# A change to a kernel

A Trainium2 kernel in raw Bass for eight cores. Each change is traced through the code before it is run; then its result is given, and at the end why.

## The inputs

From the reference program:

~~~python
D_MODEL = 1024
BATCH = 8
SEQ = 2048
DEPTH = 1
DEC_BATCH = 16
DEC_SEQ = 64
PAST_LEN = 1024
CHUNK = 64
N_HEADS = 16
HEAD_DIM = 64
ATTN_DIM = N_HEADS * HEAD_DIM
CONV_DIM = 1024
CONV_WIDTH = 3
D_FF = 2816
Q_BLOCK = 128
N_MOD = 9
EPS = 1e-6
OFF_Q = 0
OFF_K = OFF_Q + ATTN_DIM
OFF_V = OFF_K + ATTN_DIM
OFF_F = OFF_V + ATTN_DIM
OFF_B = OFF_F + N_HEADS
OFF_C = OFF_B + CONV_DIM
OFF_X = OFF_C + CONV_DIM
OFF_GA = OFF_X + CONV_DIM
OFF_GC = OFF_GA + ATTN_DIM
IN_COLS = OFF_GC + CONV_DIM
MIX_DIM = ATTN_DIM
kernel_name = "fox_shortconv_macaron_adaln_stream"
def setup_inputs(seed: int = 0) -> dict:
    key = jax.random.key(seed)
    ks = jax.random.split(key, 24)
    f32 = jnp.float32
    nrm = lambda k, s, sc: jax.random.normal(k, s, f32) * sc
    gain = lambda k, s: 1.0 + 0.05 * jax.random.normal(k, s, f32)
    return {
        "x_prompt": nrm(ks[0], (BATCH, SEQ, D_MODEL), 1.0),
        "x_sample": nrm(ks[1], (DEC_BATCH, DEC_SEQ, D_MODEL), 1.0),
        "cache_k": nrm(ks[2], (DEPTH, DEC_BATCH, N_HEADS, PAST_LEN, HEAD_DIM), 1.0),
        "cache_v": nrm(ks[3], (DEPTH, DEC_BATCH, N_HEADS, PAST_LEN, HEAD_DIM), 1.0),
        "cache_logf": jax.nn.log_sigmoid(2.5 + jax.random.normal(ks[4], (DEPTH, DEC_BATCH, N_HEADS, PAST_LEN), f32)),
        "state_conv": nrm(ks[5], (DEPTH, DEC_BATCH, CONV_WIDTH - 1, CONV_DIM), 1.0),
        "c_prompt": nrm(ks[6], (BATCH, D_MODEL), 1.0),
        "c_sample": nrm(ks[7], (DEC_BATCH, D_MODEL), 1.0),
        "w_ada": nrm(ks[8], (DEPTH, D_MODEL, N_MOD * D_MODEL), D_MODEL ** -0.5),
        "b_ada": nrm(ks[9], (DEPTH, N_MOD * D_MODEL), 0.02),
        "g_ffn1": gain(ks[10], (DEPTH, D_MODEL)),
        "w_ffn1_in": nrm(ks[11], (DEPTH, D_MODEL, 2 * D_FF), D_MODEL ** -0.5),
        "w_ffn1_out": nrm(ks[12], (DEPTH, D_FF, D_MODEL), D_FF ** -0.5),
        "g_mix": gain(ks[13], (DEPTH, D_MODEL)),
        "w_in": nrm(ks[14], (DEPTH, D_MODEL, IN_COLS), D_MODEL ** -0.5),
        "b_f": jax.random.uniform(ks[15], (DEPTH, N_HEADS), f32, 1.0, 4.0),
        "conv_w": nrm(ks[16], (DEPTH, CONV_WIDTH, CONV_DIM), CONV_WIDTH ** -0.5),
        "w_out": nrm(ks[17], (DEPTH, MIX_DIM, D_MODEL), MIX_DIM ** -0.5),
        "g_ffn2": gain(ks[18], (DEPTH, D_MODEL)),
        "w_ffn2_in": nrm(ks[19], (DEPTH, D_MODEL, 2 * D_FF), D_MODEL ** -0.5),
        "w_ffn2_out": nrm(ks[20], (DEPTH, D_FF, D_MODEL), D_FF ** -0.5),
        "g_final": gain(ks[21], (D_MODEL,)),
    }
~~~

## The kernel

This version passes the check below. Parts that the changes do not touch are left out, as marked.

~~~python
import struct
import numpy as np
import concourse.bass as bass
import concourse.mybir as mybir
from concourse.bass_utils import run_bass_kernel_spmd
from contextlib import ExitStack
F32 = mybir.dt.float32
BF16 = mybir.dt.bfloat16
AF = mybir.ActivationFunctionType
ALU = mybir.AluOpType
NCORES = 8
D = 1024
NT = 2176
# ... lines 14 to 16 left out
DFF = 2816
NJ = 22
# ... lines 19 to 26 left out
TBS = [(0, 512), (512, 512), (1024, 512), (1536, 512), (2048, 128)]
# ... lines 28 to 31 left out
def bfpair(v):
    hi = struct.unpack("<I", struct.pack("<f", v))[0] >> 16
# ... lines 34 to 45 left out
    def mark(self, key):
        self.count += self.step
        self.value[key] = self.count
        return self.h, self.step
    def at(self, key):
        return self.value[key]
class Lane:
# ... lines 53 to 56 left out
    def wait_ge(self, sig, key):
        if self.dry:
            return
        v = sig.at(key)
        if self.met.get(sig.name, 0) < v:
            self.met[sig.name] = v
            self.e.wait_ge(sig.h, v)
class Stub:
    def __getattr__(self, name):
        return lambda *a, **kw: self
# ... lines 67 to 73 stand in the diff
        self.add = add
        self.plan = []
        self.at = 0
        self.owner = {}
        self.freed = {}
        self.slot_of = {}
    def put(self, key, slot, n):
        self.plan.append((key, slot, n))
    def pump(self, upto=None):
        while self.at < (len(self.plan) if upto is None else upto):
            key, slot, n = self.plan[self.at]
            prev = self.owner.get(slot)
# ... lines 86 to 94 left out
def make_plan():
    plan = []
    def add(k, **kw):
        kw["k"] = k
        plan.append(kw)
# ... lines 100 to 144 left out
    emptied = {b: [] for b in range(8)}
    held = set()
    def stat_bank():
        b = 4 + cnt["stat"] % 4
        cnt["stat"] += 1
        assert b not in held
        return b
    nbank = {}
    summed = set()
    sqb_after = [None]
    sqf_after = {}
    sqs_after = {}
    tw_prev = {}
    def n_sq(p, tb, k, on="act", sqf=None):
        add("sq", p=p, tb=tb, i=k, on=on, after=sqb_after[0], sqf=sqf)
    def n_sum(p, tb, i):
        s = 0 if i == 0 else 1 + (i - 1) % 3
        add("sum", p=p, tb=tb, i=i, s=s, after=sqf_after.get(s), sqs=sqs_after.get(tb % 2))
        if i > 0:
            sqf_after[s] = ("add", p, tb, i)
# ... lines 165 to 173 stand in the diff
        else:
            sqb_after[0] = ("stat", p, tb)
    def n_mod(p, tb, i):
        t = cnt["tw"] % 2
        cnt["tw"] += 1
        add("mod", p=p, tb=tb, i=i, bank=nbank[tb], t=t, after=tw_prev.get(t))
# ... lines 180 to 232 stand in the diff
        last = kw.get("order", ALL)[-1]
        for q in range(6):
            ring.done((name, half, q), ("out", ph, last, 7))
# ... lines 236 to 246 left out
    for tb in (2, 3, 4):
# ... lines 248 to 255 left out
        bank = (4, 5, 6, 4)[q]
        add("ada_slice", q=q, bank=bank, free=list(emptied[bank]))
        emptied[bank] = [("dve", ("ada_slice", q))]
# ... lines 259 to 273 left out
        emptied[j] = [("act", ("silu", j))]
# ... lines 275 to 289 left out
    for tb in range(5):
# ... lines 291 to 304 left out
        bank = stat_bank()
        add("ada", kind=kind, bank=bank, free=list(emptied[bank]))
        emptied[bank] = [("dve", ("ada", kind))]
# ... lines 308 to 314 left out
        for tb in range(5):
# ... lines 316 to 340 left out
    def flush():
        while due:
            tick()
    stg_prev = {}
    def stage(c, tb, what):
# ... lines 346 to 352 left out
        prev = stg_prev.get(i)
        stg_prev[i] = (what, c, tb)
        return i, prev
    def proj_units(w, c, g, half, tb, evict, mark=None, last=False):
# ... lines 357 to 370 left out
    def k_units(c, tb):
        def evict(b):
            sg, prev = stage(c, tb, "ks")
# ... lines 374 to 376 left out
    def v_units(c, tg, last=False):
        tiles = list(range(tg * 4, min(17, tg * 4 + 4)))
        box = {}
        def evict():
            b = box["b"]
            sg, prev = stage(c, tg, "vs")
# ... lines 383 to 389 left out
        def u1():
            box["b"] = nxt_of("p", p_banks)
            add("vproj", c=c, tg=tg, tiles=tiles[0:2], bank=box["b"], free=list(emptied[box["b"]]),
                end=len(tiles) <= 2)
# ... lines 394 to 401 left out
    def q_units(c, tb, on_act=False):
# ... lines 403 to 417 left out
    def conv_units(c):
        units = []
        for tb in range(5):
# ... lines 421 to 430 left out
            def ev_g(b, tb=tb):
                add("cg_out", c=c, tb=tb, bank=b, first=(c, tb) not in attn_done,
                    prev=(c, tb - 1) if tb else (c - 1, 4))
# ... lines 434 to 441 left out
    def kv_units(c):
        units = []
        for tb in range(5):
            units += k_units(c, tb)
# ... lines 446 to 451 stand in the diff
    def new_step(c):
        n = step_no["n"]
        step_no["n"] += 1
# ... lines 455 to 457 left out
    def ob_next():
        x_ = rot["ob"] % 2
        rot["ob"] += 1
        return x_
# ... lines 462 to 466 left out
    def prompt_steps(c, qb, hh, obx):
# ... lines 468 to 470 left out
        for i in range(nt_):
            lo = max(i - 4 * qb, 0) * 128
            st = {}
            def S(i=i, lo=lo, st=st):
                n = st["n"] = new_step(c)
                st["b"] = nxt_of("s", S_BANKS)
                add("S", n=n, c=c, qb=qb, hh=hh, i=i, lo=lo, diag=i >= 4 * qb, bank=st["b"],
                    free=list(emptied[st["b"]]))
            def E(lo=lo, st=st):
                exp_of(st["n"], st, lo=lo, hi=512)
            def V(i=i, lo=lo, st=st):
                if i == 0:
                    box["o"] = nxt_of("o", O_BANKS)
                    box["free"] = list(emptied[box["o"]])
                add("V", n=st["n"], c=c, qb=qb, hh=hh, i=i, lo=lo, pt=st["pt"], bank=box["o"],
                    free=box["free"] if i == 0 else [])
                pt_after[st["pt"]] = ("V", st["n"])
                if i == nt_ - 1:
                    if hh == 0:
                        obx["x"] = ob_next()
# ... lines 491 to 497 stand in the diff
    def sample_steps(c, s, obx):
        steps = []
        box = {}
        for part in range(3):
            st = {}
            def S(part=part, st=st):
                n = st["n"] = new_step(c)
                st["b"] = nxt_of("s", S_BANKS)
                add("SS", n=n, c=c, s=s, part=part, bank=st["b"], free=list(emptied[st["b"]]))
# ... lines 507 to 509 left out
            def V(part=part, st=st):
# ... lines 511 to 513 left out
                add("SV", n=st["n"], c=c, s=s, part=part, pt=st["pt"], bank=box["o"],
                    free=box["free"] if part == 0 else [])
                pt_after[st["pt"]] = ("V", st["n"])
                if part == 2:
                    if s == 0:
                        obx["x"] = ob_next()
                    x_ = obx["x"]
# ... lines 521 to 526 left out
    def transpose_out(c, tb, x_, nt_):
        b = nxt_of("p", p_banks)
        add("tr", c=c, tb=tb, ob=x_, nt=nt_, bank=b, free=list(emptied[b]))
        ob_after[x_] = ("tr", c, tb)
        held.add(b)
        later(1, lambda: (gate_out(c, tb, b), held.discard(b)))
# ... lines 533 to 535 left out
        assert (c, tb) in ga_evicted, (c, tb)
        add("gate_out", c=c, tb=tb, bank=b, first=(c, tb) not in conv_done)
        attn_done.add((c, tb))
        emptied[b] = [("dve", ("go", c, tb))]
# ... lines 540 to 560 left out
        bank = nxt_of("p", p_banks)
# ... lines 562 to 586 left out
    modq.extend([lambda i=i: n_mod(1, 3, i) for i in range(8)])
# ... lines 588 to 601 left out
    for tb in (3, 4):
        run_mods(q_units(0, tb, True))
    add("const_rows", st=1)
    for tb in (0, 4):
# ... lines 606 to 612 left out
        for qb in range(4):
# ... lines 614 to 679 left out
        side_one()
    flush()
    add("conv_state")
# ... lines 683 to 689 stand in the diff
        for j in range(JB2):
            ffn_in("w2i", j, tb)
# ... lines 692 to 710 stand in the diff
def build_program():
    plan, slot_of, gates = make_plan()
    nc = bass.Bass("TRN2", target_bir_lowering=False)
    def din(name, shape):
        return nc.dram_tensor(name, list(shape), F32, kind="ExternalInput").ap()
    def dout(name, shape):
        return nc.dram_tensor(name, list(shape), F32, kind="ExternalOutput").ap()
# ... lines 718 to 727 left out
    w2i = din("w2i", [NJ * 128, 2048])
    w2o = din("w2o", [DFF, D])
# ... lines 730 to 743 left out
    with ExitStack() as ctx:
        def sb(name, shape, dt):
            return ctx.enter_context(nc.sbuf_tensor(name, list(shape), dt))
        RX = sb("RX", [128, XTOT], F32)
        H = sb("H", [128, 8, NT], BF16)
        RG = sb("RG", [128, 11 * NT], BF16)
        gv = RG[:, :].rearrange("p (j t) -> p j t", j=11)
# ... lines 751 to 756 left out
        ones_bf = sb("ones_bf", [128, 128], BF16)
# ... lines 758 to 762 left out
        TW = [sb("tw%d" % i, [128, 512], F32) for i in range(6)]
        WF = sb("WF", [128, 128], BF16)
        CF = sb("CF", [128, 24], F32)
        CSB = sb("CSB", [128, 24], BF16)
        CW = sb("CW", [128, 24], F32)
        CWH = sb("CWH", [128, 24], F32)
        SCT = sb("SCT", [128, 32], F32)
        CVO = sb("CVO", [128, 48], F32)
        BFt = sb("BFt", [16, 1], F32)
        FL = sb("FL", [16, 2], F32)
        REC = sb("REC", [128, 8], F32)
        PB = [ctx.enter_context(nc.psum_tensor("pb%d" % i, [128, 512], F32)) for i in range(8)]
        SQB = [SCR[:, i * 512:(i + 1) * 512] for i in range(8)]
        SQF = [SCR[:, i * 1024:(i + 1) * 1024].bitcast(F32) for i in range(4)]
        SQS = [TW[3 + i][:, 256:512].bitcast(BF16) for i in range(2)]
        SAB = [TW[3 + i][:, 0:256].bitcast(BF16) for i in range(2)]
        LNT = TW[2]
        ONESF = TW[5]
        T_C, T_CY, T_GC, T_M, T_A = TW[0], TW[1], TW[2], TW[3], TW[4]
        def xt(k, tb):
            n = TBS[tb][1]
            o = XOFF[tb] + k * n
            return RX[:, o:o + n]
        def xblock(tb):
            return slice(XOFF[tb], XOFF[tb] + 8 * TBS[tb][1])
# ... lines 788 to 828 left out
        derv = DER[:, :].rearrange("p (a k s) -> p a k s", a=5, s=3)
        g3v = G3[:, :].rearrange("p (a k s) -> p a k s", a=4, s=3)
        def mod_ap(kind, k, seq):
# ... lines 832 to 837 stand in the diff
        def weights_src(key):
            if key[0] == "w1i":
                return w1i[key[1] * 128:(key[1] + 1) * 128, :]
            if key[0] == "w2i":
                return w2i[key[1] * 128:(key[1] + 1) * 128, :]
# ... lines 843 to 866 left out
        pe_done = sem("pe_done")
        act_done = sem("act_done")
        dve_done = sem("dve_done")
        pool_done = sem("pool_done")
# ... lines 871 to 894 left out
        def tensor_program(pe):
            mm = pe.e.matmul
# ... lines 897 to 903 left out
            for t in plan:
                k = t["k"]
                if k == "stat":
                    p, tb, b = t["p"], t["tb"], t["bank"]
                    n = TBS[tb][1]
                    pe.wait_ge(pool_done, "ones")
                    bank_free(t)
                    if t["summed"]:
                        pe.wait_ge(pool_done, ("add", p, tb, 7))
                        ins = mm(PB[b][:, 0:n], lhsT=ones_bf[:], rhs=SQS[tb % 2][:, 0:n], start=True, stop=True)
                    else:
                        if t["on_vec"]:
# ... lines 916 to 925 stand in the diff
                    pe.wait_ge(ada_in[q], 0)
                    bank_free(t)
                    for i_, kind in enumerate((1, 0)):
                        v = ada_early(kind, q).rearrange("p (j k n) -> p j k n", j=2, k=8)
                        for j2 in range(2):
                            o = i_ * 6 + j2 * 3
                            for i in range(8):
                                ins = mm(PB[b][:, o:o + 3], lhsT=v[:, j2, i, :], rhs=CSB[:, i * 3:i * 3 + 3],
# ... lines 934 to 948 left out
                elif k == "first":
# ... lines 950 to 953 left out
                    for j in range(2):
                        v = wtile(("w1i", j))
                        for a in range(2):
                            ins = mm(PB[2 * a + j][:, 0:512], lhsT=v[:, a, i, :], rhs=H[:, i, 0:512],
                                     start=i == 0, stop=i == 7)
                    ins.then_inc(*pe_done.mark(("first", i)))
                elif k == "ffn":
                    tb, n_ = t["tb"], t["n"]
                    t0, n = TBS[tb]
# ... lines 963 to 969 stand in the diff
                            ins = mm(PB[b][:, 0:n], lhsT=v[:, a, i, :], rhs=H[:, i, t0:t0 + n],
                                     start=i == 0, stop=i == 7)
                        ins.then_inc(*pe_done.mark(("ffab"[0:2] + "ab"[a], n_)))
                elif k == "out":
                    ph, tb, mo, b = t["ph"], t["tb"], t["mo"], t["bank"]
                    t0, n = TBS[tb]
                    tiles = PH_TILES[ph]
                    for key in tiles:
# ... lines 978 to 989 stand in the diff
                    ins.then_inc(*pe_done.mark(("out", ph, tb, mo)))
                elif k == "proj":
                    c, tb, b = t["c"], t["tb"], t["bank"]
                    t0, n = TBS[tb]
# ... lines 994 to 997 left out
                    for i in range(4 * t["part"], 4 * t["part"] + 4):
                        ins = mm(PB[b][:, 0:n], lhsT=v[:, t["half"], i, :], rhs=H[:, i, t0:t0 + n],
# ... lines 1000 to 1025 left out
                elif k == "S":
                    c, qb, hh, i, lo, b = t["c"], t["qb"], t["hh"], t["i"], t["lo"], t["bank"]
# ... lines 1028 to 1030 left out
                    if c == 0:
                        pe.wait_ge(act_done, ("q", c, qb))
# ... lines 1033 to 1035 left out
                    else:
                        pe.wait_ge(dve_done, ("q", c, qb))
# ... lines 1038 to 1044 left out
                elif k == "V":
                    c, qb, hh, i, lo, b = t["c"], t["qb"], t["hh"], t["i"], t["lo"], t["bank"]
# ... lines 1047 to 1107 left out
        def scalar_program(act):
            actv = act.e.activation
            for t in plan:
                k = t["k"]
                if k == "csb":
                    act.wait_ge(c_in, 0)
                    actv(out=CSB[:], in_=CF[:], func=AF.Silu).then_inc(*act_done.mark("csb"))
                elif k == "sq":
# ... lines 1116 to 1123 left out
                    if t["after"] is not None:
                        act.wait_ge(pe_done, t["after"])
                    if t["sqf"] is not None:
                        act.wait_ge(pool_done, t["sqf"])
                    actv(out=SQB[i][:, 0:n], in_=xt(i, tb), func=AF.Square).then_inc(*act_done.mark(("sq", p, tb, i)))
                elif k == "sum":
                    p, tb, i = t["p"], t["tb"], t["i"]
                    n = TBS[tb][1]
                    act.wait_ge(dve_done, ("x", X_PH[p], tb, i))
                    if t["after"] is not None:
                        act.wait_ge(pool_done, t["after"])
                    actv(out=SQF[t["s"]][:, 0:n], in_=xt(i, tb), func=AF.Square).then_inc(
                        *act_done.mark(("sqf", p, tb, i)))
# ... lines 1137 to 1147 stand in the diff
                    t0 = TBS[tb][0]
                    act.wait_ge(dve_done, ("mod", p, tb, i))
                    for (lo, ln_, seq_) in segs(tb):
                        ins = actv(out=H[:, i, t0 + lo:t0 + lo + ln_], in_=TW[t["t"]][:, lo:lo + ln_], func=AF.Identity,
                                   bias=mod_ap(SH_OF[p], i, seq_), scale=1.0)
                    ins.then_inc(*act_done.mark(("mod", p, tb, i)))
                elif k == "first_out":
                    act.wait_ge(pe_done, ("first", 7))
                    for j in range(2):
                        actv(out=SAB[j][:, 0:512], in_=PB[j][:, 0:512], func=AF.Silu).then_inc(
                            *act_done.mark(("silu", j)))
                elif k == "ffn":
                    n = TBS[t["tb"]][1]
# ... lines 1161 to 1167 stand in the diff
                    n = TBS[tb][1]
                    if k == "k_out":
                        act.wait_ge(dve_done, ("k", c, tb))
                    else:
                        act.wait_ge(dve_done, ("v", c, tb))
                    act.wait_ge(x_spilled[1 if t["sg"][0] == "g" else 3], 0)
                    if t["prev"] is not None:
                        act.wait_ge(stg_out[t["sg"]], t["prev"])
                    actv(out=STG[t["sg"]][:, 0:n], in_=PB[b][:, 0:n], func=AF.Copy).then_inc(
# ... lines 1177 to 1188 left out
                elif k == "ga_out":
# ... lines 1190 to 1197 left out
                    actv(out=TA[:, t0:t0 + n], in_=PB[b][:, 0:n], func=AF.Tanh, scale=0.5).then_inc(
                        *act_done.mark(("ga", c, tb)))
                elif k == "cc_out":
# ... lines 1201 to 1203 left out
                    if t["prev"] is not None:
                        act.wait_ge(dve_done, ("cx", *t["prev"]))
                    actv(out=T_C[:, 0:n], in_=PB[b][:, 0:n], func=AF.Copy).then_inc(*act_done.mark(("cc", c, tb)))
                elif k == "cg_out":
# ... lines 1208 to 1210 left out
                    if t["prev"][0] >= 0:
                        act.wait_ge(dve_done, ("cm", *t["prev"]))
                    actv(out=T_GC[:, 0:n], in_=PB[b][:, 0:n], func=AF.Tanh, scale=0.5).then_inc(
                        *act_done.mark(("cg", c, tb)))
                elif k == "f_log":
# ... lines 1216 to 1221 left out
                    actv(out=FT2[:, 0:n], in_=FT1[:, 0:n], func=AF.Abs).then_inc(*act_done.mark(("f_abs", tb)))
                    act.wait_ge(act_done, ("f_abs", tb))
                    actv(out=FT2[:, 0:n], in_=FT2[:, 0:n], func=AF.Exp, scale=-1.0).then_inc(
                        *act_done.mark(("f_exp", tb)))
                    act.wait_ge(act_done, ("f_exp", tb))
                    actv(out=FT2[:, 0:n], in_=FT2[:, 0:n], func=AF.Ln, bias=1.0, scale=1.0).then_inc(
                        *act_done.mark(("f_ln", tb)))
                elif k == "exp":
                    lo, hi = t["lo"], t["hi"]
# ... lines 1231 to 1235 left out
        def vector_program(dve):
# ... lines 1237 to 1239 left out
            for t in plan:
# ... lines 1241 to 1251 left out
                elif k == "ada_slice":
# ... lines 1253 to 1260 left out
                    v.scalar_tensor_tensor(
                        out=DER[:, q * 6:q * 6 + 6], in0=MOD[:, 24 + q * 6:30 + q * 6], scalar=1.0,
                        in1=G3[:, q * 6:q * 6 + 6], op0=ALU.add, op1=ALU.mult).then_inc(
                        *dve_done.mark(("ada_slice", q)))
                elif k == "ada":
# ... lines 1266 to 1268 left out
                    ins = v.tensor_tensor(out=MOD[:, sl24], in0=PB[b][:, 0:24], in1=BADA[:, sl24], op=ALU.add)
                    if kind in ADA_OF:
# ... lines 1271 to 1273 left out
                        ins = v.scalar_tensor_tensor(
# ... lines 1275 to 1283 left out
                elif k == "mod":
                    p, tb, i, b = t["p"], t["tb"], t["i"], t["bank"]
                    x_ = xt(i, tb)
                    dve.wait_ge(act_done, ("rstd", p, tb))
                    if t["after"] is not None:
                        dve.wait_ge(act_done, t["after"])
# ... lines 1290 to 1294 left out
                    for (lo, ln_, seq_) in segs(tb):
                        ins = v.scalar_tensor_tensor(
# ... lines 1297 to 1299 left out
                elif k == "ones":
                    v.memset(ONESF[:], 1.0).then_inc(*dve_done.mark("ones"))
                    dve.wait_ge(const_in, "conv")
                    v.tensor_scalar(out=CWH[:], in0=CW[:], scalar1=0.5, scalar2=None, op0=ALU.mult).then_inc(
                        *dve_done.mark("cwh"))
                elif k == "first_out":
                    for j in range(2):
                        dve.wait_ge(act_done, ("silu", j))
                        v.tensor_tensor(out=gv[:, j, 0:512], in0=PB[2 + j][:, 0:512], in1=SAB[j][:, 0:512],
                                        op=ALU.mult).then_inc(*dve_done.mark(("gate", j)))
                elif k == "ffn":
                    tb, j, n_ = t["tb"], t["j"], t["n"]
                    t0, n = TBS[tb]
                    dve.wait_ge(pe_done, ("ffb", n_))
# ... lines 1314 to 1320 stand in the diff
                    dve.wait_ge(lfc_in[hf], s)
                    own("ones")
                    if hf == 1:
                        own(("csum", s, 0))
                    if s == 1:
                        dve.wait_ge(pool_done, ("csplit", 0, hf))
                    v.tensor_tensor_scan(
                        out=cF[hf], data0=ONESF[0:16, :], data1=cA[hf], initial=0.0 if hf == 0 else cF[0][:, 511:512],
                        op0=ALU.mult, op1=ALU.subtract).then_inc(*dve_done.mark(("csum", s, hf)))
# ... lines 1330 to 1332 left out
                elif k == "resid":
                    ph, tb, mo, b = t["ph"], t["tb"], t["mo"], t["bank"]
                    x_ = xt(mo, tb)
                    dve.wait_ge(pe_done, ("out", ph, tb, mo))
# ... lines 1337 to 1343 left out
                    else:
                        own(("x", ph - 1, tb, mo))
                    for (lo, ln_, seq_) in segs(tb):
                        ins = v.scalar_tensor_tensor(
                            out=x_[:, lo:lo + ln_], in0=PB[b][:, lo:lo + ln_],
                            scalar=mod_ap(5, mo, seq_) if ph == 2 else der_ap(3 if ph < 2 else 4, mo, seq_),
                            in1=x_[:, lo:lo + ln_], op0=ALU.mult, op1=ALU.add)
                    ins.then_inc(*dve_done.mark(("x", ph, tb, mo)))
                elif k == "final":
# ... lines 1353 to 1362 stand in the diff
                    t0, n = TBS[tb]
                    dve.wait_ge(pe_done, ("proj", "k", c, tb))
                    if c < 2:
# ... lines 1366 to 1383 left out
                elif k == "q_out":
# ... lines 1385 to 1389 left out
                    if c == 1:
                        dve.wait_ge(pool_done, ("f_split", 4))
# ... lines 1392 to 1396 left out
                elif k == "cx_out":
                    c, tb, b = t["c"], t["tb"], t["bank"]
                    t0, n = TBS[tb]
                    if tb == 0:
                        dve.wait_ge(const_in, "conv")
                        if c == 0:
                            dve.wait_ge(pool_done, ("f_split", 4))
                            dve.wait_ge(pool_done, "u_pad")
# ... lines 1405 to 1408 left out
                    if tb < 4:
                        w = 512
                        v.tensor_tensor(out=U[:, 2 + t0:2 + t0 + n], in0=PB[b][:, 0:n], in1=T_C[:, 0:n],
                                        op=ALU.mult).then_inc(*dve_done.mark(("cx", c, tb)))
                        own(("cx", c, tb))
                    else:
                        w = 130
                        v.tensor_tensor(
                            out=U[:, 2050:2182].rearrange("p (s r) -> p s r", s=2)[:, :, 2:66],
                            in0=PB[b][:, 0:128].rearrange("p (s r) -> p s r", s=2),
                            in1=T_C[:, 0:128].rearrange("p (s r) -> p s r", s=2), op=ALU.mult).then_inc(
# ... lines 1420 to 1433 left out
                elif k == "cb_out":
# ... lines 1435 to 1438 left out
                    if tb < 4:
                        ins = v.tensor_tensor(out=T_M[:, 0:n], in0=PB[b][:, 0:n], in1=T_CY[:, 0:n], op=ALU.mult)
                    else:
                        ins = v.tensor_tensor(
# ... lines 1443 to 1489 left out
                elif k == "fin":
                    c, qb, hh, b = t["c"], t["qb"], t["hh"], t["bank"]
# ... lines 1492 to 1558 left out
        def gpsimd_program(pool):
            g = pool.e
            last = [None]
            def own():
                if last[0] is not None:
                    pool.wait_ge(pool_done, last[0])
            def end(ins, key):
                ins.then_inc(*pool_done.mark(key))
                last[0] = key
# ... lines 1568 to 1577 left out
            for t in plan:
# ... lines 1579 to 1585 left out
                elif k == "wload":
                    slot, key = t["slot"], t["key"]
                    if t["after"] is not None:
                        pool.wait_ge(pe_done, t["after"])
# ... lines 1590 to 1616 left out
                elif k == "sum":
                    p, tb, i = t["p"], t["tb"], t["i"]
                    if i == 0:
                        continue
                    n = TBS[tb][1]
                    pool.wait_ge(act_done, ("sqf", p, tb, i))
                    if i == 7 and t["sqs"] is not None:
                        pool.wait_ge(pe_done, t["sqs"])
                    own()
                    o = SQF[0] if i < 7 else SQS[tb % 2]
                    end(g.tensor_tensor(out=o[:, 0:n], in0=SQF[0][:, 0:n], in1=SQF[t["s"]][:, 0:n], op=ALU.add),
                        ("add", p, tb, i))
                elif k == "csum":
                    s, hf = t["s"], t["hf"]
                    pool.wait_ge(dve_done, ("csum", s, hf))
# ... lines 1632 to 1637 stand in the diff
                        pool.wait_ge(x_spilled[0], 0)
                        pool.wait_ge(x_spilled[1], 0)
                        pool.wait_ge(act_done, ("mod", 1, 1, 7))
                    else:
# ... lines 1642 to 1659 left out
                elif k == "vc_rows":
                    own()
                    pool.wait_ge(act_done, ("sqf", 1, 3, 7))
                    end(g.memset(vc_ext[:, :, :, :, 64:66].bitcast(F32), bfpair(2.0)), "vc_rows")
                elif k == "cache_in":
                    c = t["c"]
                    if t["after"] is not None:
                        pool.wait_ge(pe_done, ("V", t["after"]))
# ... lines 1668 to 1683 left out
                elif k == "row_in" and t["c"] == 0:
                    lo, hi = (0, 512) if t["part"] == 0 else (512, NT)
# ... lines 1686 to 1692 left out
                    g.dma_start(out=q_aug[0][64:65, :, lo:hi], in_=fd[0:1, 0:2, lo:hi]).then_inc(*sig.mark("q"))
                    g.dma_start(out=k_aug[0][65:68, :, lo:hi], in_=fd[:, 0:2, lo:hi]).then_inc(*sig.mark("k"))
        def sync_program(sp):
            s_ = sp.e
            for t in plan:
# ... lines 1698 to 1716 left out
                elif k == "lfc_in":
                    s, hf = t["s"], t["hf"]
                    if s == 1:
                        sp.wait_ge(dve_done, ("csum", 0, hf))
                    else:
                        sp.wait_ge(pe_done, ("ada_slice", 3))
                    s_.dma_start(out=cA[hf], in_=lfc[s, :, hf * 512:hf * 512 + 512]).then_inc(*lfc_in[hf].mark(s))
                elif k == "csum":
                    s, hf = t["s"], t["hf"]
                    sp.wait_ge(pool_done, ("csplit", s, hf))
                    s_.dma_start(out=fcd[:, :, s, hf * 512:hf * 512 + 512].rearrange("r h t -> h r t"),
                                 in_=cH).then_inc(*fcd_out.mark((s, hf)))
                elif k == "spill":
                    tb = t["tb"]
                    sp.wait_ge(dve_done, ("x", 1, tb, 7))
                    s_.dma_start(out=xs[:, xblock(tb)], in_=RX[:, xblock(tb)]).then_inc(*x_spilled[tb].mark(0))
                elif k in ("k_out", "v_out"):
# ... lines 1734 to 1736 left out
                    sp.wait_ge(act_done, key)
# ... lines 1738 to 1740 left out
                elif k == "f_sum":
                    tb = t["tb"]
                    t0, n = TBS[tb]
                    sp.wait_ge(dve_done, ("flf", tb))
                    s_.dma_start(out=lfo[:, t0:t0 + n], in_=FLFA[:, t0:t0 + n]).then_inc(*lf_out.mark(tb))
                elif k == "cache_in":
                    c = t["c"]
                    sp.wait_ge(fcd_out, (1, 1))
                    sp.wait_ge(pool_done, "kc_one")
                    if t["after"] is not None:
                        sp.wait_ge(pe_done, ("V", t["after"]))
# ... lines 1752 to 1754 left out
                elif k == "row_in" and t["c"] > 0:
                    c = t["c"]
                    st = c % 2
                    sp.wait_ge(fd_out[0], 0)
                    sp.wait_ge(fd_out[1], 4)
                    sp.wait_ge(pool_done, ("v_one", 1))
                    if t["after"] is not None:
                        sp.wait_ge(pe_done, ("V", t["after"]))
# ... lines 1763 to 1766 left out
                elif k == "x_back":
                    tb = t["tb"]
                    sp.wait_ge(x_spilled[tb], 0)
                    sp.wait_ge(pe_done, ("V", t["after"]))
                    if tb == 1:
                        for i in range(3):
                            sp.wait_ge(stg_out[("g", i)], stg_last[("g", i)])
                    if tb == 2:
                        sp.wait_ge(pe_done, ("tr", 7, 3))
                    if tb >= 3:
                        sp.wait_ge(dve_done, ("go", 7, 3))
                    s_.dma_start(out=RX[:, xblock(tb)], in_=xs[:, xblock(tb)]).then_inc(*x_in[tb].mark("back"))
                elif k == "conv_state":
                    sp.wait_ge(dve_done, ("cv", 7))
                    s_.dma_start(out=cvo, in_=CVO[:, :]).then_inc(*cv_out.mark(0))
                elif k == "final" and t["i"] % 4 == 3:
# ... lines 1783 to 1789 stand in the diff
            sp.wait_ge(lf_out, 4)
            for i, key in stg_last.items():
                sp.wait_ge(stg_out[i], key)
# ... lines 1793 to 1796 left out
        for program in (tensor_program, scalar_program, vector_program, gpsimd_program, sync_program):
# ... lines 1798 to 1818 left out
def _prep(x_prompt, x_sample, cache_k, cache_v, cache_logf, state_conv, c_prompt, c_sample,
# ... lines 1820 to 1849 left out
        "w2i": ffn_tiles(w_ffn2_in), "w2o": f(w_ffn2_out)[0],
# ... lines 1851 to 1853 left out
    for c in range(NCORES):
        s0, s1 = 2 * c, 2 * c + 1
        xt = np.concatenate([x_prompt[c], x_sample[s0], x_sample[s1]], axis=0)
# ... lines 1857 to 1910 left out
~~~

## The check

Each version is built for the chip and then run in the instruction-level simulator with its race detector on. The run must end, and the outputs must be finite and agree with the reference within bounds. A version can fail by a data race, a semaphore race, a deadlock, NaN or inf, wrong values, a read of memory that it has not written, or a refusal by the build. The simulator fills memory that was never written with NaN and refuses most reads of bytes that still belong to an earlier tile.

## Change 1, to the kernel above

~~~diff
--- before.py
+++ after.py
@@ -67,7 +67,7 @@
 MID = (0, 1, 2, 4, 3)
 ALL = (0, 1, 2, 3, 4)
 ADA_AT = {8: 2, 12: 3, 13: 4, 14: 5, 15: 6, 16: 7, 17: 8}
-JB1, JB2 = 7, 2
+JB1, JB2 = 7, 4
 S_BANKS, O_BANKS = [0, 1, 2], [3, 4]
 class Ring:
     def __init__(self, add):
@@ -165,9 +165,14 @@
             if i == 7:
                 sqf_after[0] = ("add", p, tb, 7)
                 summed.add(tb)
-    def n_stats(p, tb, on_vec=False):
-        bank = nbank[tb] = stat_bank()
-        add("stat", p=p, tb=tb, bank=bank, summed=tb in summed, on_vec=on_vec, free=list(emptied[bank]))
+    def n_stats(p, tb, on_vec=False, lo=0, hi=8):
+        if lo == 0:
+            nbank[tb] = stat_bank()
+        bank = nbank[tb]
+        add("stat", p=p, tb=tb, bank=bank, summed=tb in summed, on_vec=on_vec, lo=lo, hi=hi,
+            free=list(emptied[bank]) if lo == 0 else [])
+        if hi < 8:
+            return
         if tb in summed:
             summed.discard(tb)
             sqs_after[tb % 2] = ("stat", p, tb)
@@ -180,53 +185,66 @@
         tw_prev[t] = ("mod", p, tb, i)
         emptied[nbank[tb]] = [("dve", ("mod", p, tb, i))]
     def n_final(tb, i):
-        add("final", tb=tb, i=i, bank=nbank[tb])
-        emptied[nbank[tb]] = [("dve", ("final", tb, i))]
+        on_pool = tb == 3 and i % 4 == 3
+        add("final", tb=tb, i=i, bank=nbank[tb], on_pool=on_pool)
+        emptied[nbank[tb]] = [("act", ("rstd", 3, 3))] if tb == 3 else [("dve", ("final", tb, i))]
     modq = []
     def pop_mods(m):
         for _ in range(m):
             if modq:
                 modq.pop(0)()
     gates = {}
-    def ffn_in(name, j, tb):
+    def ffn_in(name, j, tb, banks=None):
         n = cnt["ffn"]
         cnt["ffn"] += 1
-        ba, bb = n % 2, 2 + n % 2
-        add("ffn", name=name, j=j, tb=tb, n=n, free_a=list(emptied[ba]), free_b=list(emptied[bb]))
+        ba, bb = banks or (n % 2, 2 + n % 2)
+        add("ffn", name=name, j=j, tb=tb, n=n, ba=ba, bb=bb, free_a=list(emptied[ba]), free_b=list(emptied[bb]))
         emptied[ba] = [("act", ("silu", n))]
         emptied[bb] = [("dve", ("gate", n))]
         gates[(name, j, tb)] = n
     def done_j(name, j):
         ring.done((name, j), ("ffb", gates[(name, j, 4)] if (name, j, 3) not in late4 else gates[(name, j, 3)]))
     late4 = set()
-    def out_phase(ph, nk, norm=None, p=None, after_x=None, order=ALL):
+    def out_phase(ph, nk, norm=None, p=None, after_x=None, order=ALL, between=None):
         prev = None
-        sums_at = ALL if order is MID else (0, 1, 2)
-        def stat_mo(prev, tb):
-            if prev not in sums_at:
+        sums_at = (0, 1, 2) if ph == 0 else (ALL if order is MID else (0, 1, 2, 3))
+        def stats_of(tb, mo):
+            if norm is None:
+                return None
+            if ph == 1:
+                return prev if prev is not None and mo == (1 if tb < 4 else 4) else None
+            if ph == 2:
+                return {(1, 2): 0, (2, 2): 1, (3, 0): 2, (3, 3): 4}.get((tb, mo))
+            return {(1, 1): 0, (2, 1): 1, (3, 1): 2, (4, 1): 3}.get((tb, mo))
+        def mods_at(tb, mo):
+            if ph == 2:
+                return 1 if tb < 4 else mo % 2
+            if mo == 0:
                 return 0
-            return 1 if tb < 4 else (4 if nk > 8 else 6)
+            return 2 if tb < 4 else mo % 2
         for tb in order:
             for mo in range(8):
+                if between is not None:
+                    between(tb, mo)
                 bank = cnt["out"] % 4
                 cnt["out"] += 1
                 add("out", ph=ph, tb=tb, mo=mo, bank=bank, free=list(emptied[bank]))
-                if norm is not None and prev is not None and mo == stat_mo(prev, tb):
-                    n_stats(p, prev)
-                    modq.extend([lambda i=i, t=prev: norm(t, i) for i in range(8)])
+                t_ = stats_of(tb, mo)
+                if t_ is not None:
+                    n_stats(p, t_)
+                    modq.extend([lambda i=i, t=t_: norm(t, i) for i in range(8)])
                 add("resid", ph=ph, tb=tb, mo=mo, bank=bank)
                 emptied[bank] = [("dve", ("x", ph, tb, mo))]
                 if norm is not None:
                     if tb in sums_at:
                         n_sum(p, tb, mo)
                     else:
-                        n_sq(p, tb, mo, sqf=("add", p, 2, 7))
-                    if mo > 0:
-                        pop_mods(2 if tb < 4 else mo % 2)
+                        n_sq(p, tb, mo, sqf=("add", p, 3, 7))
+                    pop_mods(mods_at(tb, mo))
             prev = tb
             if after_x is not None:
                 after_x(tb)
-        if order is MID:
+        if ph == 1:
             pop_mods(8)
     def ffn_out(ph, name, half, **kw):
         out_phase(ph, 11, **kw)
@@ -446,6 +464,7 @@
             units += v_units(c, tb, last=(tb == 4))
         return units
     pt_after = {}
+    last_turn = []
     step_no = {"n": 0}
     last_step = {}
     last_sample = {}
@@ -491,7 +510,9 @@
                     x_ = obx["x"]
                     add("fin", c=c, qb=qb, hh=hh, n=st["n"], bank=box["o"], ob=x_, after=ob_after.get(x_))
                     emptied[box["o"]] = [("dve", ("fin", c, qb, hh))]
-                    if hh == 1:
+                    if hh == 1 and (c, qb) == (7, 3):
+                        last_turn.append(lambda: transpose_out(c, qb, x_, 4))
+                    elif hh == 1:
                         later(3, lambda: transpose_out(c, qb, x_, 4))
             steps.append(((512 - lo) / 512.0 + 0.25, S, E, V))
         return steps
@@ -683,7 +704,12 @@
     for tb in (2, 3, 4):
         add("x_back", tb=tb, after=last_step[7])
     ring.done("kc", ("V", last_sample[7]))
-    out_phase(2, 8, norm=lambda tb, i: n_mod(2, tb, i), p=2, order=MID)
+    def last_block_turned(tb, mo):
+        if (tb, mo) == (0, 3):
+            last_turn.pop()()
+        elif (tb, mo) == (0, 5):
+            flush()
+    out_phase(2, 8, norm=lambda tb, i: n_mod(2, tb, i), p=2, order=MID, between=last_block_turned)
     for q in range(4):
         ring.done(("wout", q), ("out", 2, 3, 7))
     for tb in MID:
@@ -692,19 +718,26 @@
             if tb == 0 and j == 0:
                 n_stats(2, 3)
                 modq.extend([lambda i=i: n_mod(2, 3, i) for i in range(8)])
-            pop_mods(2)
+            else:
+                pop_mods(2)
     late4.update(("w2i", j, 3) for j in range(JB2))
     for j in range(JB2):
         done_j("w2i", j)
     for j in range(JB2, 22):
         if j == 11:
             ffn_out(3, "w2o", 0)
-        for tb in range(5):
+        for tb in range(5 if j < 20 else 4):
             ffn_in("w2i", j, tb)
-        done_j("w2i", j)
-    ffn_out(4, "w2o", 1, norm=n_final, p=3)
+        if j < 20:
+            done_j("w2i", j)
+    def last_small_tiles(tb, mo):
+        if (tb, mo) == (4, 0):
+            ffn_in("w2i", 20, 4, banks=(4, 5))
+            ffn_in("w2i", 21, 4, banks=(6, 7))
+    out_phase(4, 11, norm=n_final, p=3, between=last_small_tiles)
+    n_stats(3, 4, lo=0, hi=6)
+    n_stats(3, 4, lo=6, hi=8)
     pop_mods(8)
-    n_stats(3, 4)
     for i in range(8):
         n_final(4, i)
     return plan, ring.slot_of, gates
@@ -832,6 +865,10 @@
             return modv[:, kind * 8 + k, seq:seq + 1]
         def der_ap(a, k, seq):
             return derv[:, a, k, seq:seq + 1]
+        def rstd_of(p, tb, bank):
+            if (p, tb) == (3, 3):
+                return TW[0][:, :]
+            return PB[bank][:, 0:TBS[tb][1]]
         def ada_early(kind, q):
             o = ((1 - kind) * 4 + q) * 2048
             return RG[:, o:o + 2048]
@@ -916,10 +953,11 @@
                             pe.wait_ge(dve_done, ("sq", p, tb, 7))
                             pe.wait_ge(act_done, ("sq", p, tb, 6))
                         else:
-                            pe.wait_ge(act_done, ("sq", p, tb, 7))
-                        for i in range(8):
+                            pe.wait_ge(act_done, ("sq", p, tb, t["hi"] - 1))
+                        for i in range(t["lo"], t["hi"]):
                             ins = mm(PB[b][:, 0:n], lhsT=ones_bf[:], rhs=SQB[i][:, 0:n], start=i == 0, stop=i == 7)
-                    ins.then_inc(*pe_done.mark(("stat", p, tb)))
+                    if t["hi"] == 8:
+                        ins.then_inc(*pe_done.mark(("stat", p, tb)))
                 elif k == "ada_slice":
                     q, b = t["q"], t["bank"]
                     pe.wait_ge(act_done, "csb")
@@ -963,7 +1001,7 @@
                     weights_ready((t["name"], t["j"]))
                     h_ready(0 if t["name"] == "w1i" else 2, tb)
                     v = wtile((t["name"], t["j"]))
-                    for a, b, free in ((0, n_ % 2, t["free_a"]), (1, 2 + n_ % 2, t["free_b"])):
+                    for a, b, free in ((0, t["ba"], t["free_a"]), (1, t["bb"], t["free_b"])):
                         for who, key in free:
                             pe.wait_ge(done[who], key)
                         for i in range(8):
@@ -978,12 +1016,16 @@
                         weights_ready(key)
                     if ph == 2:
                         pe.wait_ge(dve_done, ("m", 7, tb))
+                    elif (ph, tb) == (4, 4):
+                        pe.wait_ge(dve_done, ("gate", gates[("w2i", 19, 4)]))
                     else:
                         pe.wait_ge(dve_done, ("gate", gates[("w1i" if ph < 2 else "w2i", 10 + 11 * (ph in (1, 4)), tb)]))
                     bank_free(t)
                     nk = 8 if ph == 2 else 11
                     src = mv if ph == 2 else gv
                     for q in range(nk):
+                        if (ph, tb) == (4, 4) and q > 8:
+                            pe.wait_ge(dve_done, ("gate", gates[("w2i", 11 + q, 4)]))
                         o = (q % 2) * 1024 + mo * 128
                         ins = mm(PB[b][:, 0:n], lhsT=WS[slot_of[tiles[q // 2]]][:, o:o + 128],
                                  rhs=src[:, q, t0:t0 + n], start=q == 0, stop=q == nk - 1)
@@ -1137,11 +1179,13 @@
                 elif k == "stat":
                     p, tb, b = t["p"], t["tb"], t["bank"]
                     n = TBS[tb][1]
+                    if t["hi"] < 8:
+                        continue
                     act.wait_ge(pe_done, ("stat", p, tb))
                     actv(out=LNT[:, 0:n], in_=PB[b][:, 0:n], func=AF.Ln, bias=EPS, scale=1.0 / D).then_inc(
                         *act_done.mark(("ln", p, tb)))
                     act.wait_ge(act_done, ("ln", p, tb))
-                    actv(out=PB[b][:, 0:n], in_=LNT[:, 0:n], func=AF.Exp, scale=-0.5).then_inc(
+                    actv(out=rstd_of(p, tb, b), in_=LNT[:, 0:n], func=AF.Exp, scale=-0.5).then_inc(
                         *act_done.mark(("rstd", p, tb)))
                 elif k == "mod":
                     p, tb, i = t["p"], t["tb"], t["i"]
@@ -1161,7 +1205,7 @@
                     n_ = t["n"]
                     act.wait_ge(pe_done, ("ffa", n_))
                     act.wait_ge(dve_done, ("gate", n_ - 2))
-                    actv(out=SAB[n_ % 2][:, 0:n], in_=PB[n_ % 2][:, 0:n], func=AF.Silu).then_inc(
+                    actv(out=SAB[n_ % 2][:, 0:n], in_=PB[t["ba"]][:, 0:n], func=AF.Silu).then_inc(
                         *act_done.mark(("silu", n_)))
                 elif k in ("k_out", "v_out"):
                     c, tb, b = t["c"], t["tb"], t["bank"]
@@ -1314,7 +1358,7 @@
                     dve.wait_ge(act_done, ("silu", n_))
                     if t["name"] == "w1i" and j == JB1:
                         dve.wait_ge(fcd_out, (1, 1))
-                    v.tensor_tensor(out=gv[:, j % 11, t0:t0 + n], in0=PB[2 + n_ % 2][:, 0:n],
+                    v.tensor_tensor(out=gv[:, j % 11, t0:t0 + n], in0=PB[t["bb"]][:, 0:n],
                                     in1=SAB[n_ % 2][:, 0:n], op=ALU.mult).then_inc(*dve_done.mark(("gate", n_)))
                 elif k == "csum":
                     s, hf = t["s"], t["hf"]
@@ -1353,10 +1397,12 @@
                     tb, i, b = t["tb"], t["i"], t["bank"]
                     n = TBS[tb][1]
                     x_ = xt(i, tb)
+                    if t["on_pool"]:
+                        continue
                     dve.wait_ge(act_done, ("rstd", 3, tb))
                     own(("x", 4, tb, i))
                     v.scalar_tensor_tensor(
-                        out=x_, in0=x_, scalar=g3v[:, 3, i, 0:1], in1=PB[b][:, 0:n], op0=ALU.mult,
+                        out=x_, in0=x_, scalar=g3v[:, 3, i, 0:1], in1=rstd_of(3, tb, b), op0=ALU.mult,
                         op1=ALU.mult).then_inc(*dve_done.mark(("final", tb, i)))
                 elif k == "k_out":
                     c, tb, b = t["c"], t["tb"], t["bank"]
@@ -1632,6 +1678,13 @@
                     if (s, hf) != (0, 0):
                         pool.wait_ge(fcd_out, ((0, 0), (0, 1), (1, 0))[2 * s + hf - 1])
                     split(cF[hf], cR, cH, 512, ("csplit", s, hf))
+                elif k == "final" and t["on_pool"]:
+                    tb, i = t["tb"], t["i"]
+                    x_ = xt(i, tb)
+                    pool.wait_ge(act_done, ("rstd", 3, tb))
+                    pool.wait_ge(dve_done, ("x", 4, tb, i))
+                    end(g.scalar_tensor_tensor(out=x_, in0=x_, scalar=g3v[:, 3, i, 0:1], in1=rstd_of(3, tb, t["bank"]),
+                                               op0=ALU.mult, op1=ALU.mult), ("final", tb, i))
                 elif k == "const_rows":
                     st = t["st"]
                     if st == 0:
@@ -1783,7 +1836,11 @@
                     tb, i = t["tb"], t["i"]
                     n = TBS[tb][1]
                     o = XOFF[tb] + (i - 3) * n
-                    sp.wait_ge(dve_done, ("final", tb, i))
+                    if tb == 3:
+                        sp.wait_ge(dve_done, ("final", tb, i - 1))
+                        sp.wait_ge(pool_done, ("final", tb, i))
+                    else:
+                        sp.wait_ge(dve_done, ("final", tb, i))
                     s_.dma_start(out=yT[:, o:o + 4 * n], in_=RX[:, o:o + 4 * n]).then_inc(*y_out.mark((tb, i)))
             sp.wait_ge(y_out, (4, 7))
             sp.wait_ge(cv_out, 0)
~~~

### Trace

1. Hunks in diff order.
- `JB2` goes from 2 to 4: four `w2i` tiles in the per-block loop after phase 2.
- `n_stats` gets `lo`/`hi`; a part with `hi < 8` returns early.
- `n_final` gets `on_pool`; for tb 3 the bank is freed by act `("rstd", 3, 3)`.
- `ffn_in` takes explicit banks.
- `out_phase`: new `sums_at`, `stats_of`, `mods_at` and `between`; it touches the `SQS`/`SQF` ordering keys and stat banks 4 to 7.
- The last prompt transpose is deferred into phase 2.
- `w2i` 20 and 21 for tb 4 move into phase 4, on banks 4/5 and 6/7.
- `rstd_of`: the rstd of (3,3) goes to `TW[0]`.
- PE, ACT, DVE, Pool and SP programs follow these: split stat, bank names, gate waits, Pool `final`, output waits.

2. `JB2 = 4`. The loop over MID = (0,1,2,4,3) runs j = 0..3 per block. `late4` covers j 0..3 for tb 3, so `done_j` keys on the tb 3 gate, which is the last one in MID order. Whether the weight ring has slots for it depends on lines left out; no finding rests on that.

3. Modulations after phase 2. `mods_at` gives 1 per mo for tb < 4 and `mo % 2` for tb 4. Stats of tb 0 come at (1,2): six mods in tb 1, two in tb 2 at mo 0 and 1. Stats of tb 1 at (2,2): six in tb 2, two in tb 4 at mo 1 and 3. Stats of tb 2 at (3,0): eight pops in tb 3. Stats of tb 4 at (3,3): its mods queue behind those of tb 2 and remain after the phase. In the FFN loop (0, j=0) pops nothing; j = 1..3 and (1, j=0) pop the eight of tb 4; the next four pops take tb 3. Both finish before `ffn_in` for tb 4 and tb 3. This closes.

4. Stat banks in phase 2. Five stats rotate over four banks. The fifth, for tb 3, reuses the bank of tb 0, whose `emptied` entry is by then `("mod", 2, 0, 7)`. This closes.

5. The square sums of phase 2. `order` is MID, so `sums_at` is ALL and every block, tb 4 included, goes through `n_sum`. `SQS[tb % 2]` holds the finished sum: tb 0, 2 and 4 share `SQS[0]`; tb 1 and 3 share `SQS[1]`. The reuse guard is `sqs=sqs_after.get(tb % 2)`, read when the plan entry is made, and `sqs_after[tb % 2] = ("stat", p, tb)` is set only in `n_stats`.
- tb 0, i = 7: writes `SQS[0]`. `n_stats(2, 0)` at (1,2) sets `sqs_after[0]` to ("stat",2,0).
- tb 2, i = 7: guard ("stat",2,0). Right.
- tb 4, i = 7: the fourth block in MID. Has `n_stats(2, 2)` been called yet? The table says `(3, 0): 2`, and tb 3 is the fifth block. It has not, so the guard is still ("stat",2,0).
The value in `SQS[0]` for tb 2 has not been read when the plan adds the sum of tb 4.

6. Does something else hold that Pool write back? Pool for (2,4,7): `pool.wait_ge(act_done, ("sqf", p, tb, i))`, then `pool.wait_ge(pe_done, t["sqs"])` with ("stat",2,0), then `own()`, its own previous add. It then writes `SQS[0][:, 0:128]`.
ACT's `sqf` (2,4,7) waits for DVE `("x", 2, 4, 7)` and an earlier Pool add. That residual waits for PE `("out", 2, 4, 7)`. On PE the later entries are out (2,3,0), then stat (2,2). ACT's own stat (2,2) entry is also later in the plan. None of these waits reaches ("stat",2,2).

7. The reader side. PE stat (2,2) waits for `bank_free` and `pe.wait_ge(pool_done, ("add", p, tb, 7))` with (2,2,7), an add long done. It reads `SQS[0][:, 0:512]`. It does not wait for add (2,4,7), nor does that add wait for it. The common 128 columns are thus read by PE and written by Pool with no order. Out (2,3,0) in front of the stat does not wait for add (2,4,7) in the printed lines: it waits for weights, `("m", 7, 3)` and a bank freed by an x key of (2,4,4): 32 outs precede tb 3, bank 0, and the last user of bank 0 is out 28, mo 4 of tb 4. If Pool is first, the first 128 tokens of tb 2 get the sums of tb 4, so the rstd would be wrong as well.

8. Is the old placement different? Before, stats of tb 2 came inside the tb 4 block at mo 6, ahead of its mo 7 sum, so the guard was current. Phase 1 keeps that through `prev` at mo 4. The fault is new in phase 2 only. For tb 3, i = 7 the guard is ("stat",2,1), set at (2,2), which is right for `SQS[1]`.

9. Phase 4. `sums_at` is (0,1,2,3); tb 4 goes by `n_sq` with `sqf=("add", 3, 3, 7)`, which exists. Stats (1,1), (2,1), (3,1), (4,1) precede each reuse: tb 2 is guarded by stat (3,0), tb 3 by stat (3,1). This closes.

10. Banks 4 to 7 for `w2i` 20 and 21 at (4,0): finals of tb 2 are popped at (3,1)..(3,4), so all four banks have `emptied` entries from finished users, passed as `free_a`/`free_b`. Stat (3,3) then takes its bank after a silu or gate key. `SAB[n_ % 2]` keeps the gate `n_ - 2` wait. Out (4,4) waits for gate 19, and at q = 9 and 10 for gates 20 and 21. This closes.

11. Split stat: the 0..6 part waits for sq 5, the 6..8 part for sq 7; `start=i == 0` appears once, and only the second part marks. PE executes matmuls in program order, as the Trainium skill's TensorE page says. The four remaining finals of tb 3 go after it. This closes.

12. Pool `final`: operands are `RX`, `G3` and `TW[0]`, all SBUF, so the PSUM ban does not apply; it waits for rstd (3,3) and x (4,3,i). SP waits for DVE i-1 and Pool i, i = 3 and 7. This closes.

13. The deferred transpose: `last_turn` is used at (0,3), and `flush()` at (0,5) precedes out (2,3,*), which waits for `("m", 7, 3)`. Bank holds end before the first stat at (1,2). Its buffers are partly in lines left out.

14. Ranking: the `SQS[0]` overwrite in steps 5 to 7 holds on every schedule as an unordered write and read of the same SBUF bytes; wrong values are a possible consequence. No build refusal is shown in the printed lines. The forecast is a data race between Pool's add (2,4,7) and PE's stat (2,2).

Verdict before the run: it fails with a data race (chance of passing: 4 in 100).

### Result

The version was refused by the build.

~~~text
ValueError: I-22070: Engine Pool is invalid for TensorScalarPtr instruction. Must be DVE. A scalar_tensor_tensor runs only on the Vector engine (DVE), and the compiler refuses the program. Use nc.vector.scalar_tensor_tensor
  line 1964, in kernel: _NC_CACHE["nc"] = build_program()
  line 1868, in build_program: @block.gpsimd
  line 1870, in _: gpsimd_program(Lane(eng, False))
  line 1686, in gpsimd_program: end(g.scalar_tensor_tensor(out=x_, in0=x_, scalar=g3v[:, 3, i, 0:1], in1=rstd_of(3, tb, t["bank"]),
~~~

## Trying a fix

The message refuses the Pool program: `g.scalar_tensor_tensor` is a TensorScalarPtr instruction, and Engine Pool is invalid for it. The line set off by the change is the new `final` branch, used for tb 3 at i = 3 and 7. Step 12 cleared its operands and waits, but not the instruction. A repair can keep the product with rstd on Pool and apply the gain `g3v[:, 3, i, 0:1]` elsewhere. Pool already runs `tensor_tensor` on SBUF float32, and ACT takes a per-partition scale, so ACT can scale the block after Pool, and SP must wait for ACT. Returning both blocks to DVE would undo the offload. The refusal also hides the race of steps 5 to 7: add (2,4,7) reuses `SQS[0]` under guard ("stat",2,0). Placing stats of tb 2 at (4,7), before that sum's plan entry, makes the guard ("stat",2,2).

~~~diff
--- before.py
+++ after.py
@@ -215,5 +215,5 @@
                 return prev if prev is not None and mo == (1 if tb < 4 else 4) else None
             if ph == 2:
-                return {(1, 2): 0, (2, 2): 1, (3, 0): 2, (3, 3): 4}.get((tb, mo))
+                return {(1, 2): 0, (2, 2): 1, (4, 7): 2, (3, 3): 4}.get((tb, mo))
             return {(1, 1): 0, (2, 1): 1, (3, 1): 2, (4, 1): 3}.get((tb, mo))
         def mods_at(tb, mo):
@@ -1188,4 +1188,10 @@
                     actv(out=rstd_of(p, tb, b), in_=LNT[:, 0:n], func=AF.Exp, scale=-0.5).then_inc(
                         *act_done.mark(("rstd", p, tb)))
+                elif k == "final" and t["on_pool"]:
+                    tb, i = t["tb"], t["i"]
+                    x_ = xt(i, tb)
+                    act.wait_ge(pool_done, ("final", tb, i))
+                    actv(out=x_, in_=x_, func=AF.Identity, scale=g3v[:, 3, i, 0:1]).then_inc(
+                        *act_done.mark(("final", tb, i)))
                 elif k == "mod":
                     p, tb, i = t["p"], t["tb"], t["i"]
@@ -1684,6 +1690,6 @@
                     pool.wait_ge(act_done, ("rstd", 3, tb))
                     pool.wait_ge(dve_done, ("x", 4, tb, i))
-                    end(g.scalar_tensor_tensor(out=x_, in0=x_, scalar=g3v[:, 3, i, 0:1], in1=rstd_of(3, tb, t["bank"]),
-                                               op0=ALU.mult, op1=ALU.mult), ("final", tb, i))
+                    end(g.tensor_tensor(out=x_, in0=x_, in1=rstd_of(3, tb, t["bank"]), op=ALU.mult),
+                        ("final", tb, i))
                 elif k == "const_rows":
                     st = t["st"]
@@ -1839,5 +1845,5 @@
                     if tb == 3:
                         sp.wait_ge(dve_done, ("final", tb, i - 1))
-                        sp.wait_ge(pool_done, ("final", tb, i))
+                        sp.wait_ge(act_done, ("final", tb, i))
                     else:
                         sp.wait_ge(dve_done, ("final", tb, i))
~~~

Pool now issues only a product of two tensors, ACT waits for it before scaling in place, and SP waits for ACT, so the chain closes without a cycle. Stats of tb 2 follow out (2,4,7) on PE and precede the add that overwrites `SQS[0]`; no wait leads back. The modulations move by one entry and still finish before their use. The risks are a rule on ACT's pointer scale, and an ordering fault of the deferred transpose in left-out lines. Chance of passing: 69 in 100.

The patched version passed the check.

The pass confirms that Pool accepts the `tensor_tensor` and ScalarE the pointer scale; the patched version was not run on a chip. The patch cures the refusal. Pool keeps the product with rstd, but ScalarE takes a second pass over both blocks, and SP now waits for ScalarE, which itself waits for Pool; its wait for DVE stays as it was. The move of the stats of block 2 to (4, 7) puts them before block 4's last sum; no run tested that hunk alone, so the race of steps 5 to 7 was never reported.

## Why change 1 failed

The message gives the rule that decides the case: a `scalar_tensor_tensor` runs only on the Vector engine. Before the change every printed one stood in `vector_program`, and DVE made all the finals. The refusal comes while the program is being built, so no race could be reported first.

No run showed a second fault. The rule behind the other hunk is that a buffer's reuse guard read from a table such as `sqs_after` is fixed when the plan entry is made, so with such a guard the entry of the buffer's last reader has to stand before the entry of its next writer.

On a chip. The build refuses this version, so no program exists and nothing reaches a chip.

The trace in hindsight. Step 12 went wrong. It looked at the Pool `final`, checked that `RX`, `G3` and `TW[0]` are SBUF, and closed on "the PSUM ban does not apply". It assumed that an opcode whose operands Pool can reach is an opcode Pool accepts. Step 14 then said that no build refusal is shown. The added line is printed, and every other printed `scalar_tensor_tensor` stands in `vector_program`, while the printed Pool arithmetic in `sum` is a `tensor_tensor`; that pointed to an unchecked opcode, though the rule itself comes from the message.

Steps 5 to 7 stand on the printed lines, but no run tested them, since the build stopped first. The patched version does not have that fault: its stats of block 2 come at (4, 7), ahead of block 4's last sum. Step 14 ranked that run-time fault first, and a refusal precedes any run.

To carry over. When a change moves work to Pool, check that the engine accepts the opcode as well as that it can reach the operands: here `scalar_tensor_tensor` was refused on Pool, while `tensor_tensor` was accepted.
